# A change to a kernel

A Trainium2 kernel in raw Bass for eight cores. Each change is traced through the code before it is run; then its result is given, and at the end why.

## The inputs

From the reference program:

~~~python
D_MODEL = 1024
BATCH = 8
SEQ = 2048
DEPTH = 4
DEC_BATCH = 128
DEC_SEQ = 4
PAST_LEN = 16384
PAGE_SIZE = 128
EPS = 1e-6
N_A = (DEPTH + 1) // 2
N_B = DEPTH // 2
CHUNK = 128
D_V = 2 * D_MODEL
H_A = 8
HD_A = D_V // H_A
POOL_WINDOWS = (2, 4, 8, 16)
N_POOL_GROUPS = len(POOL_WINDOWS)
GD_B = D_MODEL // N_POOL_GROUPS
POOL_BUF = max(POOL_WINDOWS) - 1
D_FF = 2816
CONV_W = 3
kernel_name = "hybrid_gmlp_pool_convffn_step"
def setup_inputs(seed: int = 0) -> dict:
    key = jax.random.key(seed)
    ks = jax.random.split(key, 20)
    f32 = jnp.float32
    nrm = lambda k, shape, s: jax.random.normal(k, shape, f32) * s
    return {
        "x_prompt": nrm(ks[0], (BATCH, SEQ, D_MODEL), 1.0),
        "x_sample": nrm(ks[1], (DEC_BATCH, DEC_SEQ, D_MODEL), 1.0),
        "state_pool": nrm(ks[2], (N_B, DEC_BATCH, POOL_BUF, D_MODEL), 1.0),
        "state_ffn_conv": nrm(ks[3], (DEPTH, DEC_BATCH, CONV_W - 1, D_FF), 0.5),
        "norm_mix": 1.0 + nrm(ks[4], (DEPTH, D_MODEL), 0.05),
        "norm_ffn": 1.0 + nrm(ks[5], (DEPTH, D_MODEL), 0.05),
        "norm_final": 1.0 + nrm(ks[6], (D_MODEL,), 0.05),
        "w_in_a": nrm(ks[7], (N_A, D_MODEL, 2 * D_V), D_MODEL ** -0.5),
        "g_v_a": 1.0 + nrm(ks[8], (N_A, D_V), 0.05),
        "w_s_a": nrm(ks[9], (N_A, H_A, CHUNK, CHUNK), CHUNK ** -0.5),
        "b_s_a": 1.0 + nrm(ks[10], (N_A, H_A, CHUNK), 0.05),
        "w_out_a": nrm(ks[11], (N_A, D_V, D_MODEL), D_V ** -0.5),
        "w_pool_b": nrm(ks[12], (N_B, N_POOL_GROUPS, GD_B, GD_B), GD_B ** -0.5),
        "scale_b": 1.0 + nrm(ks[13], (N_B, D_MODEL), 0.1),
        "w_gate": nrm(ks[14], (DEPTH, D_MODEL, D_FF), D_MODEL ** -0.5),
        "w_val": nrm(ks[15], (DEPTH, D_MODEL, D_FF), D_MODEL ** -0.5),
        "conv_w": nrm(ks[16], (DEPTH, CONV_W, D_FF), CONV_W ** -0.5),
        "conv_b": nrm(ks[17], (DEPTH, D_FF), 0.01),
        "w_down": nrm(ks[18], (DEPTH, D_FF, D_MODEL), D_FF ** -0.5),
    }
~~~

## The kernel

This version passes the check below. Parts that the changes do not touch are left out, as marked.

~~~python
import numpy as np
from contextlib import ExitStack
import concourse.bass as bass
import concourse.mybir as mybir
from concourse.bass_utils import run_bass_kernel_spmd
F32 = mybir.dt.float32
BF16 = mybir.dt.bfloat16
I32 = mybir.dt.int32
AF = mybir.ActivationFunctionType
ALU = mybir.AluOpType
N_CORES = 8
D = 1024
# ... lines 13 to 17 left out
NG = 2
NP = 1024
NS = 32
NT = NP + NS
TB = [0, 384, 768, 1056]
TW = [384, 384, 288]
KC = 8
# ... lines 25 to 33 left out
def span(c):
    return c * 128, (128 if c < 8 else NS)
def cols(tt):
    return slice(TB[tt], TB[tt + 1])
class Job:
    def __init__(self, name, f):
        self.name = name
        self.f = f
        self.banks = ()
        self.back = ()
    def __getitem__(self, k):
        return self.f[k]
class Plan:
    def __init__(self):
        self.jobs = []
        self.value = {}
        self.num = {}
        self.ready = {}
        self.clock = 0.0
        self.later = []
        self.nlater = 0
        self.tags = set()
# ... lines 56 to 62 stand in the diff
        self.live = []
        self.head = 0
        self.pos = 0
    def up(self, sig, key=None, by=1):
        self.value[sig] = self.value.get(sig, 0) + by
        self.num[sig, key] = self.value[sig]
        return sig, self.value[sig]
    def job(self, name, cost=0.0, **f):
        j = Job(name, f)
        self.jobs.append(j)
        self.clock += cost
        return j
    def at(self, t, fn):
        self.later.append((t, self.nlater, fn))
        self.nlater += 1
        self.later.sort(key=lambda x: (x[0], x[1]))
    def after(self, d, fn):
        self.at(self.clock + d, fn)
# ... lines 81 to 93 left out
    def oldest(self):
        return min((b for b in range(8) if b not in self.held), key=lambda b: self.age[b])
    def oldest_pair(self):
        free = [p for p in PAIRS if p[0] not in self.held and p[1] not in self.held]
# ... lines 98 to 108 stand in the diff
        self.units[key] = self.stream[-1]
    def pump(self):
        while self.pos < len(self.stream):
            u = self.stream[self.pos]
# ... lines 113 to 120 left out
            u["sem"] = f"d_ring{self.pos % NRS}"
# ... lines 122 to 126 left out
            u["landed"] = self.up(u["sem"], u["key"], 16)
            self.live.append(u)
            self.pos += 1
    def ensure(self, key):
        self.pump()
        assert "off" in self.units[key], key
        return self.units[key]
    def release(self, key, signal):
        u = self.units[key]
        u["freed_by"] = signal
# ... lines 137 to 139 left out
def make_plan():
    p = Plan()
    up, after, at = p.up, p.after, p.at
# ... lines 143 to 161 left out
    def load_x(g, c):
        buf, k = ("xq", c - 3) if g == 0 and 3 <= c < 6 else ("xs", c % 3)
        p.job("load_x", g=g, c=c, buf=buf, k=k)
        up(f"d_{buf}{k}", (g, c), 16)
    def h_stat(g, tt):
        p.job("h_stat", g=g, tt=tt)
        for c in range(3 * tt, 3 * tt + 3):
            up("hsq", (g, c))
        up("hst", (g, tt))
    def h_prod(g, tt):
        p.job("h_prod", g=g, tt=tt)
        for c in range(3 * tt, 3 * tt + 3):
            up("hprod", (g, c))
    def h_mm(g, c):
        j = p.job("h_mm", 0.5, g=g, c=c)
        up("hmm", (g, c))
        p.give(j, p.oldest_pair())
        s = up("hcopy", (g, c))
        p.ready[6 * g, c // 3] = s
        p.given_back(j.banks, s)
# ... lines 182 to 184 left out
    def x_turn(g, c, banks=None, stg=False):
        j = p.job("x_turn", 1.15, g=g, c=c, stg=stg)
        s = up("xt", (g, c))
        if stg:
# ... lines 189 to 194 stand in the diff
        p.give(j, p.oldest_pair())
        if g + 1 < NG:
            up("ysq", (g, c))
        p.given_back(j.banks, up("yout", (g, c)))
# ... lines 199 to 201 left out
            up(f"d_y{c % 3}", (g, c), 16)
    def tok_stats(sid, tt, toks, groups, own):
        j = p.job("tok_stats", 0.15 * len(toks), sid=sid, tt=tt, toks=toks, groups=groups, own=own)
        up("tok", (sid, tt))
# ... lines 206 to 215 stand in the diff
            up("ssq", (sid, tt))
            box.append(b)
        def s2():
            p.job("rstd", sid=sid, tt=tt, bank=box[0])
            p.held.remove(box[0])
# ... lines 221 to 231 stand in the diff
            after(d0 + 3.8 + 1.6 * i, lambda i=i: s3(i))
        after(d0 + 8.6, lambda: s3(3))
    def residual(sid, dc, tt, sq, pl=None):
        up("res", (sid, dc, tt))
        if sq and 2 <= dc < 7:
            up("fold", (sid, dc - 1, tt))
        if sq:
            up("sq", (sid, dc, tt))
        if sq == "pool":
            up("xg", (sid, dc, tt))
    def pool_tile(g, l, sid, tt, done):
# ... lines 243 to 246 left out
        def stats():
            toks = [(i, c * 128, span(c)[1]) for i, c in enumerate(chunks)]
            if tt == 2:
                toks.append((3, NP - 15, 47))
            tok_stats(sid, tt, toks, [(128, 0, 3)] if tt < 2 else [(128, 0, 2), (NS, 2, 3), (47, 3, 4)], False)
            if tt == 2:
                p.job("h47", sid=sid, l=l)
                up("h47", sid)
        def z(c, h):
            jb = p.job("z", 0.45, g=g, l=l, sid=sid, tt=tt, c=c, h=h)
            up("z", (sid, c, h))
            p.give(jb, [p.oldest()])
            p.given_back(jb.banks, up("zc", (sid, c, h)))
        def hist():
# ... lines 261 to 270 left out
        def rows():
# ... lines 272 to 296 left out
    def tile_done(g, l, sid, tt, nxt):
        done = lambda: p.tags.add(("h", sid + 1, tt))
# ... lines 299 to 309 left out
        elif nxt == "ffn":
            std_norm(sid, sid + 1, tt, 4 + l, 2.5, (5, 6, 7), done)
        else:
            pool_tile(g, l + 1, sid, tt, done)
# ... lines 314 to 318 left out
    def conv_turn():
        j = p.job("conv_turn", 0.7, n=ncv[0])
        up("cvt", ncv[0])
        p.give(j, [p.oldest()])
        p.given_back(j.banks, up("as0", ncv[0]))
        ncv[0] += 1
    def conv_out(g, l, sid):
# ... lines 326 to 328 left out
        p.give(j, [p.oldest()])
        p.given_back(j.banks, up("cout", sid))
        for ci in range(3):
            up(f"d_cout{ci}", sid, 16)
    def prompt_out(l, sid):
        j = p.job("prompt_out", 0.25, l=l, sid=sid, free=("d_cout0", p.value["d_cout0"]))
        up("pro", sid)
        p.give(j, [p.oldest()])
        p.given_back(j.banks, up("proc", sid))
        up("d_cout0", ("p", sid), 16)
# ... lines 339 to 345 stand in the diff
        for ci in range(3):
            up(f"d_cin{ci}", "pvf", 16)
            up(f"d_cvb{ci}", "pvf", 16)
    def pvf_turn():
        j = p.job("pvf_turn", 0.7)
        up("pvf_t")
        p.give(j, [p.oldest()])
        p.given_back(j.banks, up("pvf"))
    def one(name, sig, by=1):
        def f():
            p.job(name)
            up(sig, None, by)
        return f
# ... lines 359 to 365 left out
    def ws_turn(sid):
        for hb in range(2):
            j = p.job("ws_turn", 0.9, sid=sid, hb=hb)
            stg_free[1] = up("ws", (sid, hb))
            p.give(j, [p.oldest()])
            p.given_back(j.banks, up("wsf", (sid, hb)))
# ... lines 372 to 486 left out
    def ffn(g, l, sid, nxt):
# ... lines 488 to 537 left out
        if nxt == "final":
# ... lines 539 to 542 left out
            if g + 1 < NG:
                def gmix_load():
# ... lines 545 to 552 left out
                def hm(c):
                    h_mm(g + 1, c)
                    if c % 3 == 2:
                        p.tags.add(("h", sid + 1, c // 3))
                after(0.4, gmix_load)
                for c in range(3):
                    after(5.0, lambda c=c: load_x(g + 1, c))
                for t in range(3):
                    after(16.0 + 18.0 * t, lambda t=t: hs(t))
                for c in range(9):
                    after(25.0 + 18.0 * (c // 3) + 3.0 * (c % 3), lambda c=c: hm(c))
        sq = {"final": "fin" if g == NG - 1 else None, "std": "std", "pool": "pool"}[nxt]
# ... lines 565 to 567 left out
        for dc, tt in order:
            u = p.ensure(("D", g, l, dc))
            jb = p.job("d", TW[tt] / 109.0, u=u, l=l, sid=sid, dc=dc, tt=tt, sq=sq)
            s = up("d", (sid, dc, tt))
            p.give(jb, [p.oldest()])
            residual(sid, dc, tt, sq)
            p.given_back(jb.banks, ("res", p.num["res", (sid, dc, tt)]))
# ... lines 575 to 577 left out
                tile_done(g, l, sid, tt, nxt)
            p.tick()
            if dc < nh and tt == 2:
                p.release(("D", g, l, dc), s)
# ... lines 582 to 625 stand in the diff
        p.job("bias_rows")
        stg_free[0] = up("brow")
    at(44.0, bias_rows)
    at(34.0, pvf_load)
    at(110.0, one("carry", "d_carry", 32))
    at(80.0, one("band_load", "d_band", 16))
    at(52.0, pvf_turn)
    sid = 0
# ... lines 634 to 642 left out
def build_program():
# ... lines 644 to 679 left out
    num, ready = plan.num, plan.ready
    def at(sig, key=None):
        return sig, num[sig, key]
    es = ExitStack()
    with es:
# ... lines 685 to 696 left out
        xT, _, _ = alloc("xT", [128, KC, NT], F32)
        ring, _, _ = alloc("ring", [128, RING // 2], BF16)
        ident, _, _ = alloc("ident", [128, 128], F32)
        identB, _, _ = alloc("identB", [128, 128], BF16)
        maskT, _, _ = alloc("maskT", [128, 128], F32)
        onesb, _, _ = alloc("onesb", [128, 128], BF16)
        epsb, _, _ = alloc("epsb", [128, 1], F32)
# ... lines 704 to 712 left out
        rstd, o_rstd, _ = alloc("rstd", [128, NT], F32)
# ... lines 714 to 716 left out
        nwt, _, _ = alloc("nwt", [128, 2], F32)
# ... lines 718 to 722 left out
        hst, _, _ = alloc("hst", [128, 3, 4], F32)
        hB, _, e_hB = alloc("hB", [128, KC, NT], BF16, cursor[0])
# ... lines 725 to 735 left out
        h47, _, e_h47 = alloc("h47", [128, KC, 47], F32, e_sqb)
# ... lines 737 to 743 left out
        xbuf = {"xs": xs, "xq": xq}
# ... lines 745 to 755 left out
        def pair(b, n=1024):
            return psum[:, b * 512:b * 512 + n]
        sem = {s: es.enter_context(nc.semaphore("s_" + s)) for s in plan.value}
# ... lines 759 to 764 left out
            def wait_ge(self, sig, value):
                if self.seen.get(sig, 0) < value:
                    self.h.wait_ge(sem[sig], value)
                    self.seen[sig] = value
        def xs_slot(g, c):
            return ("xq", c - 3) if g == 0 and 3 <= c < 6 else ("xs", c % 3)
# ... lines 771 to 773 left out
        def tensor_program():
            pe = Engine(nc.tensor)
            mm, tr = nc.tensor.matmul, nc.tensor.transpose
            def bank_free(j):
                for s in j.back:
                    pe.wait_ge(*s)
            def h_mm(j):
                g, c = j["g"], j["c"]
                n = span(c)[1]
                pe.wait_ge(*at("identB"))
                pe.wait_ge(*at("hprod", (g, c)))
                bank_free(j)
                pv = pair(j.banks[0]).rearrange("p (k c) -> p k c", c=128)
                for kc in range(KC):
                    i = mm(pv[:, kc, 0:n], lhsT=ht[0:n, c % 3, kc * 128:(kc + 1) * 128], rhs=identB[0:n, 0:n], start=True, stop=True)
                i.then_inc(sem["hmm"], 1)
            def x_turn(j):
                g, c = j["g"], j["c"]
                n = span(c)[1]
                if j["stg"]:
                    src, k = stg, c % 2
                    pe.wait_ge(*at(f"d_x2{k}", (g, c)))
                else:
                    name, k = xs_slot(g, c)
                    src = xbuf[name]
                    pe.wait_ge(*at(f"d_{name}{k}", (g, c)))
                pe.wait_ge(*at("d_ident"))
                bank_free(j)
                pv = pair(j.banks[0]).rearrange("p (k c) -> p k c", c=128)
# ... lines 803 to 808 stand in the diff
                pe.wait_ge(*at("res", (j["sid"], 7, c // 3)))
                bank_free(j)
                pv = pair(j.banks[0])
                for kc in range(KC):
                    i = tr(pv[0:n, kc * 128:(kc + 1) * 128], xT[:, kc, col0:col0 + n], ident[:])
                i.then_inc(sem["yt"], 1)
            def tok_stats(j):
                sid, tt = j["sid"], j["tt"]
                pe.wait_ge(*at("ones", 0))
                pe.wait_ge(*at("fold", (sid, 5, tt)))
                pe.wait_ge(*at("sq", (sid, 7, tt)))
                bank_free(j)
                for i, t0, n in j["toks"]:
                    for kc in (5, 6, 7):
                        ins = mm(bank(j.banks[0], i, i + 1)[0:n, :], lhsT=sq_of(tt, kc, j["own"])[:, t0 - TB[tt]:t0 - TB[tt] + n],
                                 rhs=onesb[:, 0:1], start=(kc == 5), stop=(kc == KC - 1))
                ins.then_inc(sem["tok"], 1)
            def ssq(j):
                sid, tt, dcs = j["sid"], j["tt"], j["dcs"]
# ... lines 828 to 834 stand in the diff
                i.then_inc(sem["ssq"], 1)
            def pvd_turn(j):
                for n in range(4):
                    pe.wait_ge(*at(f"d_vec{n}"))
                pe.wait_ge(*at("d_ident"))
                bank_free(j)
                for kc in range(KC):
                    i = tr(bank(j.banks[0], kc * 16, kc * 16 + 11), stg[0:11, 1, kc * 128:(kc + 1) * 128], ident[0:11, 0:11])
                i.then_inc(sem["pvd_t"], 1)
            def pvf_turn(j):
# ... lines 845 to 847 left out
                bank_free(j)
                for ci, f0, nf in BLOCKS:
                    i = tr(bank(j.banks[0], f0 * 16, (f0 + nf) * 16), cin[0:nf * 16, ci, :], ident[0:nf * 16, 0:nf * 16])
                i.then_inc(sem["pvf_t"], 1)
            def conv_turn(j):
                for ci in range(3):
                    pe.wait_ge(*at(f"d_cin{ci}", j["n"]))
                bank_free(j)
                for ci, f0, nf in BLOCKS:
                    i = tr(bank(j.banks[0], f0 * 16, (f0 + nf) * 16), cin[0:nf * 16, ci, :], ident[0:nf * 16, 0:nf * 16])
                i.then_inc(sem["cvt"], 1)
            def conv_out(j):
                pe.wait_ge(*at("cst", j["sid"]))
                bank_free(j)
# ... lines 862 to 864 left out
            def prompt_out(j):
                pe.wait_ge("mT", num["mTt", (j["sid"], 2)])
# ... lines 867 to 869 left out
            def ws_turn(j):
                pe.wait_ge(*at("d_ws", j["sid"]))
                pe.wait_ge(*at("d_ident"))
# ... lines 873 to 887 left out
            def v(j):
                c, h = j["c"], j["h"]
                col0, n = span(c)
# ... lines 891 to 914 left out
            def s(j):
                sid, c, jj = j["sid"], j["c"], j["j"]
                k = c % 2
                pe.wait_ge(*at("ones", 0))
# ... lines 919 to 969 left out
            def d(j):
                dc, tt = j["dc"], j["tt"]
                w = wview(j["u"])
                pe.wait_ge("mT", num["mTt", (j["sid"], tt)])
# ... lines 974 to 982 left out
            def z(j):
                sid, tt, c, h = j["sid"], j["tt"], j["c"], j["h"]
                col0, n = span(c)
# ... lines 986 to 990 left out
                for q in range(2):
                    for cc in range(2):
                        kc = 4 * h + 2 * q + cc
                        i = mm(bank(j.banks[0], q * 256, (q + 1) * 256)[0:n, :], lhsT=hB[:, kc, col0:col0 + n], rhs=w[:, kc, :], start=(cc == 0), stop=(cc == 1))
                i.then_inc(sem["z"], 1)
            def hist(j):
# ... lines 997 to 1002 left out
                i.then_inc(sem["hist"], 1)
            def rows(j):
                pe.wait_ge(*at("h47", j["sid"]))
                bank_free(j)
                b = j.banks[0]
                for kc in range(KC):
                    i = tr(psum[0:47, b * 512 + kc * 128:b * 512 + (kc + 1) * 128], h47[:, kc, :], ident[:])
                i.then_inc(sem["rows"], 1)
            def po(j):
# ... lines 1012 to 1017 left out
                elif g > 0:
# ... lines 1019 to 1030 left out
                        mms.append((256, NS, wpv[:, 2 * gi + cc, (ec % 2) * 128:(ec % 2 + 1) * 128], pmB[:, 2 * gi + cc, :]))
                pe.wait_ge(*at("d_band"))
                pe.wait_ge(*at("zc", (sid, c0 + 2, ec // 4)))
                bank_free(j)
# ... lines 1035 to 1041 stand in the diff
                if j.name in work:
                    work[j.name](j)
        def scalar_program():
            a = Engine(nc.scalar)
            act = nc.scalar.activation
            squared = [("hsq", 0)]
            def junk_free():
                a.wait_ge(*squared[0])
            def ident_load(j):
                nc.scalar.dma_start(out=ident[:], in_=c_ident).then_inc(sem["d_ident"], 16)
# ... lines 1052 to 1059 stand in the diff
                    a.wait_ge(*at(f"d_{name}{k}", (g, c)))
                    junk_free()
                    act(out=junk[0:n, :], in_=xbuf[name][0:n, k, :], func=AF.Square, scale=1.0 / 32, accum_out=hst[0:n, 0, i:i + 1]).then_inc(sem["hsq"], 1)
                    squared[0] = at("hsq", (g, c))
            def h_mm(j):
                g, c = j["g"], j["c"]
                col0, n = span(c)
                a.wait_ge(*at("hmm", (g, c)))
                pv = pair(j.banks[0]).rearrange("p (k c) -> p k c", c=128)
                act(out=hB[:, :, col0:col0 + n], in_=pv[:, :, 0:n], func=AF.Copy).then_inc(sem["hcopy"], 1)
            def x_turn(j):
# ... lines 1071 to 1078 stand in the diff
                    n = span(c)[1]
                    a.wait_ge(*at("yt", (g, c)))
                    if c >= 4:
                        a.wait_ge(*at("yout", (g, c - 4)))
                    junk_free()
                    squared[0] = at("ysq", (g, c))
                    act(out=junk[0:n, :], in_=pair(j.banks[0])[0:n, :], func=AF.Square, scale=1.0 / 32, accum_out=vstat[0:n, c % 4, 0:1]).then_inc(sem["ysq"], 1)
            def rstd_(j):
# ... lines 1087 to 1089 left out
                a.wait_ge(*at("ones", 1))
                a.wait_ge(*at("ssq", (sid, tt)))
                act(out=rstd[:, cols(tt)], in_=bank(j["bank"], 0, TW[tt]), func=AF.Ln, bias=epsb[:, 0:1], scale=1.0 / D).then_inc(sem["ln"], 1)
                a.wait_ge(*at("ln", (sid, tt)))
                act(out=rstd[:, cols(tt)], in_=rstd[:, cols(tt)], func=AF.Exp, scale=-0.5).then_inc(sem["rstd"], 1)
            def square(sid, dc, tt, out):
                a.wait_ge(*at("res", (sid, dc, tt)))
                act(out=out, in_=xT[:, dc, cols(tt)], func=AF.Square).then_inc(sem["sq"], 1)
            def o(j):
                square(j["sid"], j["dc"], j["tt"], hB[:, j["dc"], cols(j["tt"])])
            def d(j):
                sid, dc, tt, sq = j["sid"], j["dc"], j["tt"], j["sq"]
                if sq in ("std", "fin"):
                    square(sid, dc, tt, hB[:, dc, cols(tt)])
                elif sq == "pool":
# ... lines 1105 to 1108 left out
                    act(out=hB[:, dc, cols(tt)], in_=xT[:, dc, cols(tt)], func=AF.Copy, scale=pvd[:, dc, j["l"] + 1:j["l"] + 2]).then_inc(sem["xg"], 1)
            def po(j):
                square(j["psid"], j["ec"], j["tt"], hB[:, j["ec"], cols(j["tt"])])
            def z(j):
                sid, tt, c, h = j["sid"], j["tt"], j["c"], j["h"]
                col0, n = span(c)
# ... lines 1115 to 1123 left out
            def hist(j):
                a.wait_ge(*at("hist", j["sid"]))
                act(out=pmB[:, :, :], in_=bank(j.banks[0], 0, KC * NS).rearrange("p (k c) -> p k c", c=NS), func=AF.Copy).then_inc(sem["pmB"], 1)
            def rows(j):
# ... lines 1128 to 1130 left out
                a.wait_ge(*at("rows", sid))
                act(out=stg[0:47, 1, :], in_=pair(j.banks[0])[0:47, :], func=AF.Copy, scale=nws[0:47, 2, 3:4]).then_inc(sem["rowc"], 1)
# ... lines 1133 to 1135 left out
            def conv_turn(j):
# ... lines 1137 to 1163 left out
            def v(j):
# ... lines 1165 to 1174 left out
                act(out=junk[0:n, :], in_=vsb[0:n, hs], func=AF.Square, scale=DV ** -0.5, accum_out=vstat[0:n, c % 2, h:h + 1]).then_inc(sem["vsq"], 1)
# ... lines 1176 to 1182 left out
            def v_samp(j):
# ... lines 1184 to 1190 left out
                act(out=junk[:, 0:512], in_=vsb[:, 0:512], func=AF.Square, scale=DV ** -0.5, accum_out=vstat[:, 0, 0:1]).then_inc(sem["vsq"], 1)
            def conv(j):
# ... lines 1193 to 1195 left out
                if ("fold", (sid - 1, 5, 2)) in num:
# ... lines 1197 to 1203 left out
                elif tt == 0:
                    act(out=bank(b, 0, 2), in_=ident[:, 0:2], func=AF.Copy, scale=0.0)
# ... lines 1206 to 1212 left out
                act(out=cb[:, cu, 0:nt], in_=cb[:, cu, 0:nt], func=AF.Silu).then_inc(sem["silu"], 1)
            def cst_(j):
                sid = j["sid"]
                a.wait_ge(*at("cb", (sid, 65)))
# ... lines 1217 to 1223 stand in the diff
                if j.name == "z":
                    last_z[0] = num["zc", (j["sid"], j["c"], j["h"])]
                if j.name in work:
                    work[j.name](j)
        def vector_program():
            v = Engine(nc.vector)
            tt_, ts_, stt, cp = nc.vector.tensor_tensor, nc.vector.tensor_scalar, nc.vector.scalar_tensor_tensor, nc.vector.tensor_copy
# ... lines 1231 to 1237 left out
            def rsqrt(n, k):
                x, y, t = vstat[0:n, k, 2:3], vstat[0:n, k, 3:4], nwt[0:n, 0:1]
                settle()
                step(ts_(out=y.bitcast(I32), in0=x.bitcast(I32), scalar1=-0.5, scalar2=float(0x5F3759DF), op0=ALU.mult, op1=ALU.add))
                for c in (-3.0, -12.0, -768.0):
# ... lines 1243 to 1245 left out
                    step(stt(out=y, in0=t, scalar=c, in1=y, op0=ALU.add, op1=ALU.mult))
                settle()
                return ts_(out=y, in0=y, scalar1=-1.0 / 8192, scalar2=None, op0=ALU.mult)
            def newton(bf, w):
                x, t, y = (bf[:, i, 0:w] for i in range(3))
                settle()
                step(ts_(out=y.bitcast(I32), in0=x.bitcast(I32), scalar1=-0.5, scalar2=float(0x5F3759DF), op0=ALU.mult, op1=ALU.add))
                for c in (-3.0, -12.0, -768.0):
# ... lines 1254 to 1258 left out
                    step(stt(out=y, in0=t, scalar=c, in1=y, op0=ALU.add, op1=ALU.mult))
                settle()
                return ts_(out=y, in0=y, scalar1=-1.0 / 8192, scalar2=None, op0=ALU.mult)
            def identB_(j):
                v.wait_ge(*at("d_ident"))
                cp(out=identB[:], in_=ident[:]).then_inc(sem["identB"], 1)
            def h_stat(j):
                g, tt = j["g"], j["tt"]
                v.wait_ge(*at("hsq", (g, 3 * tt + 2)))
                step(ts_(out=hst[:, 0, 0:3], in0=hst[:, 0, 0:3], scalar1=EPS, scalar2=None, op0=ALU.add))
                newton(hst, 3).then_inc(sem["hst"], 1)
            def h_prod(j):
                g, tt = j["g"], j["tt"]
                v.wait_ge(*at("hst", (g, tt)))
                v.wait_ge(*at("d_gmix", g))
                for i, c in enumerate(range(3 * tt, 3 * tt + 3)):
                    n = span(c)[1]
                    name, k = xs_slot(g, c)
# ... lines 1277 to 1282 stand in the diff
                pv = pair(j.banks[0])[0:n, :]
                if g + 1 < NG:
                    k = c % 4
                    v.wait_ge(*at("ysq", (g, c)))
                    step(ts_(out=vstat[0:n, k, 2:3], in0=vstat[0:n, k, 0:1], scalar1=EPS, scalar2=None, op0=ALU.add))
# ... lines 1288 to 1298 left out
                stt(out=out, in0=pv, scalar=rs, in1=gfin[0:n, :], op0=ALU.mult, op1=ALU.mult).then_inc(sem["yout"], 1)
            def tok_stats(j):
                sid, tt = j["sid"], j["tt"]
                v.wait_ge(*at("msm0"))
                if j["own"] is False and tt > 0:
                    v.wait_ge(*at("zc", (sid, 3 * tt - 1, 1)))
                v.wait_ge(*at("tok", (sid, tt)))
                for n, c0, c1 in j["groups"]:
                    i = ts_(out=nws[0:n, 0, c0:c1], in0=bank(j.banks[0], c0, c1)[0:n, :], scalar1=1.0 / D, scalar2=EPS, op0=ALU.mult, op1=ALU.add)
                i.then_inc(sem["tokin"], 1)
                v.wait_ge(*at("tokin", (sid, tt)))
                newton(nws, j["groups"][-1][2]).then_inc(sem["nws"], 1)
# ... lines 1311 to 1316 stand in the diff
                        op0=ALU.mult, op1=ALU.mult).then_inc(sem["hn"], 1)
            def add(sid, dc, tt, b):
                tt_(out=xT[:, dc, cols(tt)], in0=bank(b, 0, TW[tt]), in1=xT[:, dc, cols(tt)], op=ALU.add).then_inc(sem["res"], 1)
            def fold(sid, dc, tt, where, fin):
                acc = fold_acc(tt, fin)
                mine = sq_of(tt, dc, where)
                v.wait_ge(*at("sq", (sid, dc, tt)))
                if dc == 1:
                    i = tt_(out=acc, in0=sq_of(tt, 0, where), in1=mine, op=ALU.add)
                else:
                    v.wait_ge(*at("fold", (sid, dc - 1, tt)))
                    i = tt_(out=acc if dc < 5 else mine, in0=mine, in1=acc, op=ALU.add)
                i.then_inc(sem["fold"], 1)
            def o(j):
                sid, dc, tt = j["sid"], j["dc"], j["tt"]
                if j["again"]:
                    v.wait_ge(*at("xT", (1, 3 * tt + 2)))
                v.wait_ge(*at("o", (sid, dc, tt)))
                add(sid, dc, tt, j.banks[0])
                if 2 <= dc < 7:
                    fold(sid, dc - 1, tt, True, False)
            def d(j):
                sid, dc, tt, sq = j["sid"], j["dc"], j["tt"], j["sq"]
                v.wait_ge(*at("d", (sid, dc, tt)))
                add(sid, dc, tt, j.banks[0])
                if sq and 2 <= dc < 7:
                    fold(sid, dc - 1, tt, sq != "pool", sq == "fin")
            def h47_(j):
                T0 = NP - 15
                v.wait_ge(*at("res", (j["sid"], 7, 2)))
                tt_(out=h47[:, :, :], in0=xT[:, :, T0:NT], in1=pvd[:, :, j["l"]:j["l"] + 1].broadcast_to([128, KC, 47]), op=ALU.mult).then_inc(sem["h47"], 1)
            def po(j):
                ec, tt, jj = j["ec"], j["tt"], j["j"]
                v.wait_ge(*at("po", (j["sid"], ec, tt)))
                stt(out=xT[:, ec, cols(tt)], in0=bank(j.banks[0], 0, TW[tt]), scalar=pvd[:, ec, 9 + jj:10 + jj], in1=xT[:, ec, cols(tt)],
                    op0=ALU.mult, op1=ALU.add).then_inc(sem["res"], 1)
            def pvd_turn(j):
                v.wait_ge(*at("pvd_t"))
                cp(out=pvd[:, :, 0:11], in_=bank(j.banks[0], 0, 128).rearrange("p (k c) -> p k c", c=16)[:, :, 0:11]).then_inc(sem["pvd"], 1)
            def pvf_turn(j):
# ... lines 1357 to 1366 left out
            def sel_(j):
# ... lines 1368 to 1372 left out
                cp(out=sel[:, 1:4, :], in_=sel[:, 0, :].unsqueeze(1).broadcast_to([128, 3, 32])).then_inc(sem["sel"], 1)
# ... lines 1374 to 1401 left out
            def stat_samp(j):
                sid = j["sid"]
                v.wait_ge(*at("samp", sid))
                ts_(out=vstat[:, 0, 2:3], in0=bank(j.banks[0], 0, 1), scalar1=EPS, scalar2=None, op0=ALU.add).then_inc(sem["sampin"], 1)
# ... lines 1406 to 1418 left out
            def s(j):
                sid, c = j["sid"], j["c"]
                col0, n = span(c)
                v.wait_ge(*at("gelu", (sid, 15, c // 3)))
                v.wait_ge(*at("s", (sid, c)))
                if c < 8:
                    s_in, uv = psum[:, DV:2 * DV].rearrange("p (a b) -> p a b", b=128), UB[:, :, col0:col0 + n]
                else:
                    s_in = psum[:, DV:2 * DV].rearrange("p (u x) -> p u x", x=512)[:, :, 0:4 * NS].rearrange("p u (q t) -> p u q t", t=NS)
                    uv = UB[:, :, col0:col0 + n].rearrange("p (u q) t -> p u q t", q=4)
                tt_(out=uv, in0=s_in, in1=uv, op=ALU.mult).then_inc(sem["su"], 1)
            def conv(j):
# ... lines 1431 to 1436 left out
                step(stt(out=c, in0=bank(b, 1, 1 + npr), scalar=w[1], in1=c, op0=ALU.mult, op1=ALU.add))
                settle()
                i0 = stt(out=c, in0=bank(b, 0, npr), scalar=w[0], in1=c, op0=ALU.mult, op1=ALU.add)
# ... lines 1440 to 1443 left out
                step(stt(out=cv, in0=ASb[:, fc, :, 1:5], scalar=w[1], in1=cv, op0=ALU.mult, op1=ALU.add))
                settle()
                stt(out=cv, in0=ASb[:, fc, :, 0:4], scalar=w[0], in1=cv, op0=ALU.mult, op1=ALU.add)
                cp(out=convhist[:, l, fc, :], in_=bank(b, npr, npr + 2)).then_inc(sem["conv"], 1)
            def prod(j):
                sid, i, fc, tt = j["sid"], j["i"], j["fc"], j["tt"]
                nt, cu = TW[tt], i % 4
# ... lines 1451 to 1457 stand in the diff
                if j.name in work:
                    work[j.name](j)
        def gpsimd_program():
            q = Engine(nc.gpsimd)
            dma = nc.gpsimd.dma_start
            def start(j):
                nc.gpsimd.memset(onesb[:], 1.0).then_inc(sem["ones"], 1)
                nc.gpsimd.memset(epsb[:], EPS).then_inc(sem["ones"], 1)
                nc.gpsimd.memset(hst[:], 1.0).then_inc(sem["ones"], 1)
# ... lines 1467 to 1475 stand in the diff
                    q.wait_ge(*u["freed"])
                src = weights[u["name"]][u["idx"]].rearrange("(k p) f -> p k f", p=128)[:, :, u["c0"]:u["c0"] + u["cw"]]
                dma(out=wview(u), in_=src).then_inc(sem[u["sem"]], 16)
# ... lines 1479 to 1487 left out
            work = dict(start=start, wload=wload, hist_load=hist_load, setup_pool=setup_pool, band_load=band_load)
            for j in plan.jobs:
                if j.name in work:
                    work[j.name](j)
        def sync_program():
            sp = Engine(nc.sync)
# ... lines 1494 to 1496 left out
            def load_x(j):
                g, c, k = j["g"], j["c"], j["k"]
                if g == 0 and c >= 6:
                    sp.wait_ge(*plan.units["U", 0, 0, 0]["landed"])
                    sp.wait_ge(*at("xt", (0, c - 6)))
                elif g > 0 and c < 3:
                    sp.wait_ge("mT", num["mTt", (5, 2)])
                    sp.wait_ge(*at("cvo", 5))
                elif g > 0:
# ... lines 1506 to 1514 stand in the diff
                    dma(out=stg[a:b, 1, :], in_=src).then_inc(sem[f"d_vec{i}"], 16)
            def x_load(j):
                g, c = j["g"], j["c"]
                sp.wait_ge(*j["free"])
                dma(out=stg[0:span(c)[1], c % 2, :], in_=x_rows(g, c)).then_inc(sem[f"d_x2{c % 2}"], 16)
            def y_turn(j):
                g, c = j["g"], j["c"]
                n = span(c)[1]
                dst = y_prompt[g * NP + c * 128:g * NP + c * 128 + 128, :] if c < 8 else y_sample[g * NS:(g + 1) * NS, :]
                sp.wait_ge(*at("yout", (g, c)))
# ... lines 1525 to 1528 left out
            def rows(j):
                jj, sq0 = j["j"], j["g"] * 8
                sp.wait_ge(*at("rowc", j["sid"]))
# ... lines 1532 to 1534 left out
            def conv_load(j):
                r0, n = j["g"] * 16, j["n"]
                if n > 0:
                    sp.wait_ge(*at("cvt", n - 1))
                else:
                    sp.wait_ge(*at("pvf_t"))
                for ci, f0, nf in BLOCKS:
                    dma(out=cin[0:nf * 16, ci, :], in_=state_ffn[j["l"], r0:r0 + 16, f0 * 128:(f0 + nf) * 128].rearrange("r (f c) -> f r c", c=128)).then_inc(sem[f"d_cin{ci}"], 16)
            def conv_out(j):
                r0 = j["g"] * 16
                sp.wait_ge(*at("cout", j["sid"]))
                for ci, f0, nf in BLOCKS:
                    dma(out=conv_sample[j["l"], r0:r0 + 16, f0 * 128:(f0 + nf) * 128].rearrange("r (f c) -> f r c", c=128), in_=cout[0:nf * 16, ci, :]).then_inc(sem[f"d_cout{ci}"], 16)
            def prompt_out(j):
                sp.wait_ge(*at("proc", j["sid"]))
# ... lines 1550 to 1562 left out
                    dma(out=stg[32 * n:32 * n + 1, 0, 512:576].rearrange("o (j h i) -> o j h i", h=8, i=4),
                        in_=b_s_a.rearrange("j (h i) -> j h i", i=128)[:, :, 0:4].unsqueeze(0)).then_inc(sem[f"d_bias{4 + n}"], 16)
            def mask_load(j):
                dma(out=maskT[:], in_=c_maskT).then_inc(sem["d_mask"], 16)
# ... lines 1567 to 1573 stand in the diff
            def ws_load(j):
                sp.wait_ge(*j["free"])
                dma(out=stg[:, 1, :].rearrange("p (h j) -> p h j", j=128), in_=w_s_a[j["j"]].rearrange("h i j -> i h j")).then_inc(sem["d_ws"], 16)
            def msm_load(j):
                sid = j["sid"]
                sp.wait_ge(*at("msm0"))
                if ("msmp", sid - 3) in num:
                    sp.wait_ge(*at("msmp", sid - 3))
                sp.wait_ge(*at("wsf", (sid, 1)))
                for s in range(8):
                    dma(out=msmf[4 * s:4 * s + 4, :, 4 * s:4 * s + 4], in_=wsf[0:4, :, 0:4]).then_inc(sem["d_msm"], 16)
            def v_out(j):
                sr0 = j["g"] * NS
                sp.wait_ge(*at("vout", j["sid"]))
                for u in range(4):
                    dma(out=gmlp_v[j["j"], sr0:sr0 + NS, u * 512:(u + 1) * 512], in_=stg[32 * u:32 * u + 32, 0, 0:512]).then_inc(sem["d_vout"], 16)
            def gfin_load(j):
                sp.wait_ge(*at("hn", (j["sid"], 7, 2)))
                dma(out=gfin[:], in_=norm_final[0].partition_broadcast(128)).then_inc(sem["d_gfin"], 16)
            work = dict(load_x=load_x, gmix_load=gmix_load, vec_load=vec_load, x_load=x_load, y_turn=y_turn, rows=rows, conv_load=conv_load, conv_out=conv_out,
                        prompt_out=prompt_out, pvf_load=pvf_load, carry=carry, bias_load=bias_load, mask_load=mask_load, gvb_load=gvb_load, ws_load=ws_load,
                        msm_load=msm_load, v_out=v_out, gfin_load=gfin_load)
            for j in plan.jobs:
                if j.name in work:
                    work[j.name](j)
            for s, total in plan.value.items():
                if s.startswith("d_"):
                    sp.wait_ge(s, total)
# ... lines 1602 to 1607 left out
def _consts():
    ident = np.eye(128, dtype=np.float32)
# ... lines 1610 to 1629 left out
def make_in_maps(inputs, n_cores=N_CORES):
    f = lambda a: np.ascontiguousarray(np.asarray(a, dtype=np.float32))
    ident, maskT, band = _consts()
# ... lines 1633 to 1644 left out
    sp = f(inputs["state_pool"]); sf = f(inputs["state_ffn_conv"])
# ... lines 1646 to 1654 left out
def assemble(results, n_cores=N_CORES):
# ... lines 1656 to 1661 left out
    cp = np.stack(g("ffn_conv_prompt"), axis=1)
# ... lines 1663 to 1669 left out
~~~

## The check

Each version is built for the chip and then run in the instruction-level simulator with its race detector on. The run must end, and the outputs must be finite and agree with the reference within bounds. A version can fail by a data race, a semaphore race, a deadlock, NaN or inf, wrong values, a read of memory that it has not written, or a refusal by the build. The simulator fills memory that was never written with NaN and refuses most reads of bytes that still belong to an earlier tile.

## Change 1, to the kernel above

~~~diff
--- before.py
+++ after.py
@@ -56,7 +56,7 @@
         self.age = [0] * 8
         self.ages = 0
         self.held = set()
-        self.bank_back = [None] * 8
+        self.bank_back = [()] * 8
         self.units = {}
         self.stream = []
         self.retired = []
@@ -98,11 +98,11 @@
         return min(free, key=lambda p: max(self.age[p[0]], self.age[p[1]]))
     def give(self, j, banks):
         j.banks = tuple(banks)
-        j.back = tuple(self.bank_back[b] for b in banks if self.bank_back[b] is not None)
+        j.back = tuple(s for b in banks for s in self.bank_back[b])
         self.touch(*banks)
-    def given_back(self, banks, signal):
+    def given_back(self, banks, *signals):
         for b in banks:
-            self.bank_back[b] = signal
+            self.bank_back[b] = signals
         self.touch(*banks)
     def unit(self, key, name, idx, c0, cw, nk):
         self.stream.append(dict(key=key, name=name, idx=idx, c0=c0, cw=cw, nk=nk, nb=nk * cw * 2))
@@ -189,6 +189,13 @@
             stg_free[c % 2] = s
         p.give(j, banks or p.oldest_pair())
         p.given_back(j.banks, up("xT", (g, c)))
+    def x_in(g, c):
+        j = p.job("x_in", 1.15, g=g, c=c)
+        up("xt", (g, c))
+        p.give(j, p.oldest_pair())
+        up("xTb", (g, c))
+        up("xsqa", (g, c))
+        p.given_back(j.banks, up("xT", (g, c)), up("xsq", (g, c)))
     def y_turn(g, c, sid):
         j = p.job("y_turn", 1.7, g=g, c=c, sid=sid, free=stg_free[c % 2] if g + 1 < NG else None)
         up("yt", (g, c))
@@ -206,10 +213,10 @@
         p.give(j, [p.oldest()])
         p.given_back(j.banks, up("tokin", (sid, tt)))
         up("nws", (sid, tt))
-    def std_norm(sid, to, tt, gidx, d0, dcs, done):
+    def norm_steps(sid, to, tt, gidx, dcs, done, src=None):
         box = []
         def s1():
-            j = p.job("ssq", 0.16 * len(dcs), sid=sid, tt=tt, dcs=dcs)
+            j = p.job("ssq", 0.16 * len(dcs), sid=sid, tt=tt, dcs=dcs, src=src or ("sq", p.num["sq", (sid, 7, tt)]))
             b = p.oldest()
             p.held.add(b)
             p.give(j, [b])
@@ -221,11 +228,14 @@
             p.given_back(box, up("ln", (sid, tt)))
             up("rstd", (sid, tt))
         def s3(i):
-            p.job("hn", sid=sid, to=to, tt=tt, gidx=gidx, k0=2 * i)
+            p.job("hn", sid=sid, to=to, tt=tt, gidx=gidx, k0=2 * i, of_x=sid[1] if src else None)
             up("hn", (to, 2 * i, tt))
             p.ready[to, tt] = up("hn", (to, 2 * i + 1, tt))
             if i == 3:
                 done()
+        return s1, s2, s3
+    def std_norm(sid, to, tt, gidx, d0, dcs, done, src=None):
+        s1, s2, s3 = norm_steps(sid, to, tt, gidx, dcs, done, src)
         after(d0, s1)
         after(d0 + 1.5, s2)
         for i in range(3):
@@ -339,7 +349,7 @@
     def pvd_turn():
         j = p.job("pvd_turn", 0.0)
         stg_free[1] = up("pvd_t")
-        p.give(j, [7])
+        p.give(j, [p.oldest()])
         p.given_back(j.banks, up("pvd"))
     def pvf_load():
         p.job("pvf_load")
@@ -582,44 +592,37 @@
     p.job("start")
     for k in range(3):
         up("ones", k)
+    up("warm")
     for c in range(3):
         load_x(0, c)
     one("ident_load", "d_ident", 16)()
-    p.job("gmix_load", g=0, sid=0)
-    up("d_gmix", 0, 16)
+    p.job("vec_load")
+    for i in range(4):
+        up(f"d_vec{i}", None, 16)
     for c in range(3, 6):
         load_x(0, c)
     p.pump()
-    p.job("vec_load")
-    for i in range(4):
-        up(f"d_vec{i}", None, 16)
-    one("identB", "identB")()
-    h_stat(0, 0)
-    h_prod(0, 0)
-    h_stat(0, 1)
-    for c in range(3):
-        h_mm(0, c)
-    h_prod(0, 1)
-    for c in range(6):
-        x_turn(0, c)
+    def x_norm(tt):
+        return ("x", 0), 0, tt, 0
+    def x_src(tt):
+        return "xsq", p.num["xsq", (0, 3 * tt + 2)]
+    def first_tag(tt):
+        return lambda: p.tags.add(("h", 0, tt))
+    for tt in range(2):
+        for c in range(3 * tt, 3 * tt + 3):
+            x_in(0, c)
+        if tt == 0:
+            pvd_turn()
+        s1, s2, s3 = norm_steps(*x_norm(tt), range(KC), first_tag(tt), x_src(tt))
+        s1()
+        s2()
+        for i in range(4):
+            s3(i)
     for c in range(6, 9):
         load_x(0, c)
-    h_mm(0, 3)
-    p.tags.add(("h", 0, 0))
-    def first_mm(c):
-        h_mm(0, c)
-        if c % 3 == 2:
-            p.tags.add(("h", 0, c // 3))
-    for c in (4, 5):
-        after(1.2 * (c - 3), lambda c=c: first_mm(c))
-    def third():
-        h_stat(0, 2)
-        h_prod(0, 2)
-    after(8.0, third)
-    for c in range(6, 9):
-        after(16.5 + 1.3 * (c - 6), lambda c=c: first_mm(c))
-        after(20.5 + 1.3 * (c - 6), lambda c=c: x_turn(0, c))
-    at(20.0, pvd_turn)
+        after(7.5 + 1.4 * (c - 6), lambda c=c: x_in(0, c))
+    after(11.0, lambda: std_norm(*x_norm(2), 0.0, range(KC), first_tag(2), x_src(2)))
+    one("identB", "identB")()
     at(22.0, one("setup_pool", "msm0", 2))
     at(30.0, bias_load)
     def bias_rows():
@@ -803,6 +806,17 @@
                 for kc in range(KC):
                     i = tr(pv[:, kc, 0:n], src[0:n, k, kc * 128:(kc + 1) * 128], ident[0:n, 0:n])
                 i.then_inc(sem["xt"], 1)
+            def x_in(j):
+                g, c = j["g"], j["c"]
+                n = span(c)[1]
+                name, k = xs_slot(g, c)
+                pe.wait_ge(*at(f"d_{name}{k}", (g, c)))
+                pe.wait_ge(*at("d_ident"))
+                bank_free(j)
+                pv = pair(j.banks[0]).rearrange("p (k c) -> p k c", c=128)
+                for kc in range(KC):
+                    i = tr(pv[:, kc, 0:n], xbuf[name][0:n, k, kc * 128:(kc + 1) * 128], ident[0:n, 0:n])
+                i.then_inc(sem["xt"], 1)
             def y_turn(j):
                 g, c = j["g"], j["c"]
                 col0, n = span(c)
@@ -828,7 +842,7 @@
                 pe.wait_ge(*at("ones", 0))
                 if len(dcs) < KC:
                     pe.wait_ge(*at("fold", (sid, 5, tt)))
-                pe.wait_ge(*at("sq", (sid, 7, tt)))
+                pe.wait_ge(*j["src"])
                 bank_free(j)
                 for dc in dcs:
                     i = mm(bank(j.banks[0], 0, TW[tt]), lhsT=onesb[:], rhs=hB[:, dc, cols(tt)], start=(dc == dcs[0]), stop=(dc == dcs[-1]))
@@ -1035,7 +1049,7 @@
                 for n, (off, wd, lt, rh) in enumerate(mms):
                     i = mm(bank(j.banks[0], off, off + wd), lhsT=lt, rhs=rh, start=(n == 0), stop=(n == len(mms) - 1), skip_group_check=True)
                 i.then_inc(sem["po"], 1)
-            work = dict(h_mm=h_mm, x_turn=x_turn, y_turn=y_turn, tok_stats=tok_stats, ssq=ssq, pvd_turn=pvd_turn, pvf_turn=pvf_turn, conv_turn=conv_turn,
+            work = dict(h_mm=h_mm, x_turn=x_turn, x_in=x_in, y_turn=y_turn, tok_stats=tok_stats, ssq=ssq, pvd_turn=pvd_turn, pvf_turn=pvf_turn, conv_turn=conv_turn,
                         conv_out=conv_out, prompt_out=prompt_out, ws_turn=ws_turn, u=u, v=v, v_samp=v_samp, stat_samp=stat_samp, s=s, o=o, gate=gate, val=val,
                         d=d, z=z, hist=hist, rows=rows, po=po)
             for j in plan.jobs:
@@ -1052,8 +1066,8 @@
             def h_stat(j):
                 g, tt = j["g"], j["tt"]
                 a.wait_ge(*at("ones", 2))
-                if (g, tt) != (0, 0):
-                    a.wait_ge(*at("hst", (g, tt - 1) if tt else (g - 1, 2)))
+                if tt > 0:
+                    a.wait_ge(*at("hst", (g, tt - 1)))
                 for i, c in enumerate(range(3 * tt, 3 * tt + 3)):
                     n = span(c)[1]
                     name, k = xs_slot(g, c)
@@ -1071,8 +1085,20 @@
                 g, c = j["g"], j["c"]
                 col0, n = span(c)
                 a.wait_ge(*at("xt", (g, c)))
+                a.wait_ge(*at("xT", (0, 8)))
                 pv = pair(j.banks[0]).rearrange("p (k c) -> p k c", c=128)
                 act(out=xT[:, :, col0:col0 + n], in_=pv[:, :, 0:n], func=AF.Copy).then_inc(sem["xT"], 1)
+            def x_in(j):
+                g, c = j["g"], j["c"]
+                col0, n = span(c)
+                a.wait_ge(*at("xt", (g, c)))
+                pv = pair(j.banks[0]).rearrange("p (k c) -> p k c", c=128)
+                act(out=hB[:, 0:4, col0:col0 + n], in_=pv[:, 0:4, 0:n], func=AF.Square).then_inc(sem["xsqa"], 1)
+                a.wait_ge(*at("xTb", (g, c)))
+                act(out=hB[:, 4:8, col0:col0 + n], in_=pv[:, 4:8, 0:n], func=AF.Square).then_inc(sem["xsq"], 1)
+            def start(j):
+                a.wait_ge(*at("ones", 1))
+                act(out=nwt[:, 0:1], in_=epsb[:, 0:1], func=AF.Ln).then_inc(sem["warm"], 1)
             def y_turn(j):
                 g, c = j["g"], j["c"]
                 if g + 1 < NG:
@@ -1217,7 +1243,7 @@
                 a.wait_ge(*at("mT", (sid, 64)))
                 act(out=cst[:, :].rearrange("p (f s r) -> p f s r", s=8, r=2), in_=ASb[:, :, :, 4:6], func=AF.Copy).then_inc(sem["cst"], 1)
             last_z = [0]
-            work = dict(ident_load=ident_load, h_stat=h_stat, h_mm=h_mm, x_turn=x_turn, y_turn=y_turn, rstd=rstd_, o=o, d=d, po=po, z=z, hist=hist, rows=rows,
+            work = dict(start=start, ident_load=ident_load, h_stat=h_stat, h_mm=h_mm, x_turn=x_turn, x_in=x_in, y_turn=y_turn, rstd=rstd_, o=o, d=d, po=po, z=z, hist=hist, rows=rows,
                         zl=zl_copy, conv_turn=conv_turn, conv_out=conv_out, prompt_out=prompt_out, bias_rows=bias_rows, u=u, v=v, vstat=vstat_, v_samp=v_samp,
                         conv=conv, prod=prod, cst=cst_)
             for j in plan.jobs:
@@ -1277,6 +1303,14 @@
                     if c >= 3:
                         v.wait_ge(*at("hmm", (g, c - 3)))
                     stt(out=ht[0:n, i, :], in0=xbuf[name][0:n, k, :], scalar=hst[0:n, 2, i:i + 1], in1=gmix[0:n, :], op0=ALU.mult, op1=ALU.mult).then_inc(sem["hprod"], 1)
+            def x_in(j):
+                g, c = j["g"], j["c"]
+                col0, n = span(c)
+                v.wait_ge(*at("xt", (g, c)))
+                pv = pair(j.banks[0]).rearrange("p (k c) -> p k c", c=128)
+                cp(out=xT[:, 4:8, col0:col0 + n], in_=pv[:, 4:8, 0:n]).then_inc(sem["xTb"], 1)
+                v.wait_ge(*at("xsqa", (g, c)))
+                cp(out=xT[:, 0:4, col0:col0 + n], in_=pv[:, 0:4, 0:n]).then_inc(sem["xT"], 1)
             def y_turn(j):
                 g, c = j["g"], j["c"]
                 n = span(c)[1]
@@ -1311,6 +1345,8 @@
             def hn(j):
                 tt, to = j["tt"], j["to"]
                 v.wait_ge(*at("pvd"))
+                if j["of_x"] is not None:
+                    v.wait_ge(*at("xT", (j["of_x"], 3 * tt + 2)))
                 v.wait_ge(*at("rstd", (j["sid"], tt)))
                 for kc in (j["k0"], j["k0"] + 1):
                     stt(out=hB[:, kc, cols(tt)], in0=xT[:, kc, cols(tt)], scalar=pvd[:, kc, j["gidx"]:j["gidx"] + 1], in1=rstd[:, cols(tt)],
@@ -1451,7 +1487,7 @@
                 v.wait_ge(*at("val", (sid, i)))
                 v.wait_ge(*at("silu", (sid, i)))
                 tt_(out=mT[:, fc, cols(tt)], in0=cb[:, cu, 0:nt], in1=bank(j["bank"], 0, nt), op=ALU.mult).then_inc(sem["mT"], 1)
-            work = dict(identB=identB_, h_stat=h_stat, h_prod=h_prod, y_turn=y_turn, tok_stats=tok_stats, hn=hn, o=o, d=d, h47=h47_, po=po, pvd_turn=pvd_turn,
+            work = dict(identB=identB_, x_in=x_in, h_stat=h_stat, h_prod=h_prod, y_turn=y_turn, tok_stats=tok_stats, hn=hn, o=o, d=d, h47=h47_, po=po, pvd_turn=pvd_turn,
                         pvf_turn=pvf_turn, ws_turn=ws_turn, sel=sel_, spread=spread, vb=vb_, vstat=vstat_, vb_samp=vb_samp, stat_samp=stat_samp, v_out=v_out,
                         s=s, conv=conv, prod=prod)
             for j in plan.jobs:
@@ -1467,9 +1503,7 @@
             def wload(j):
                 u = j["u"]
                 if u["key"] == ("U", 0, 0, 0):
-                    q.wait_ge(*at("d_xs2", (0, 2)))
-                elif u["key"] == ("U", 0, 0, 1):
-                    q.wait_ge(*at("d_xq2", (0, 5)))
+                    q.wait_ge(*at("d_xq1", (0, 4)))
                 elif u["key"] == ("U", 0, 0, 2):
                     q.wait_ge(*plan.units["U", 0, 0, 1]["landed"])
                 if u["freed"]:
@@ -1506,9 +1540,8 @@
                     sp.wait_ge(*at("hprod", (g, c - 3)))
                 dma(out=xbuf[j["buf"]][0:span(c)[1], k, :], in_=x_rows(g, c)).then_inc(sem[f"d_{j['buf']}{k}"], 16)
             def gmix_load(j):
-                if j["g"] > 0:
-                    sp.wait_ge(*at("rows", 4))
-                    sp.wait_ge(*at("po", (4, 7, 2)))
+                sp.wait_ge(*at("rows", 4))
+                sp.wait_ge(*at("po", (4, 7, 2)))
                 dma(out=gmix[:], in_=norm_mix[0].partition_broadcast(128)).then_inc(sem["d_gmix"], 16)
             def vec_load(j):
                 for i, (src, a, b) in enumerate(((norm_mix, 0, 4), (norm_ffn, 4, 8), (norm_final, 8, 9), (scale_b, 9, 11))):
@@ -1567,7 +1600,7 @@
             def gvb_load(j):
                 sid = j["sid"]
                 if sid == 6 or sid == 0:
-                    sp.wait_ge(*at("hmm", (0, 5)))
+                    sp.wait_ge(*at("xt", (0, 5)))
                 if sid > 0:
                     sp.wait_ge(*at("d", (sid - 1, 7, 2)))
                 dma(out=gvb[:], in_=g_v_a[j["j"]].partition_broadcast(128)).then_inc(sem["d_gvb"], 16)
~~~

### Trace

1. Hunks, in order.
- `bank_back` becomes tuples, and `give`/`given_back` carry several signals.
- Plan `x_in` is added: a bank pair; semaphores xt, xTb, xsqa, xT, xsq.
- `std_norm` splits into `norm_steps`; `ssq` gains `src`, `hn` gains `of_x`.
- `pvd_turn` takes `p.oldest()` instead of bank 7.
- Prologue: the g=0 h_stat/h_prod/h_mm/x_turn and gmix_load go. x_in plus a norm with sid `("x", 0)` replace them. `warm` is new, and identB moves later.
- Tensor: `x_in`; `ssq` waits `j["src"]`.
- Scalar: the h_stat wait narrows, x_turn waits xT (0,8), `x_in` and `start` are added.
- Vector: `x_in`; `hn` may wait xT.
- GpSimd: the wload waits change. Sync: gmix_load and gvb_load waits change.

2. Do the tuples of signals stay well formed? Printed callers pass one pair, such as `up("zc", ...)` or `("res", ...)`, so `signals` is a tuple holding one pair. `give` flattens it, and `for s in j.back: pe.wait_ge(*s)` gets (name, value). x_in stores (xT, v) and (xsq, v). The empty tuple replaces None. Direct uses of `bank_back` in left-out lines cannot be judged.

3. PSUM halves in x_in. The pair view has k stride 128 fp32, so kc 0..3 are columns 0..511 (first bank) and kc 4..7 the second.
- Scalar waits xt, squares 0:4, increments xsqa, waits xTb, squares 4:8, increments xsq.
- Vector waits xt, copies 4:8, increments xTb, waits xsqa, copies 0:4, increments xT.
Could both read one bank at once? The Trainium skill makes even two reads of one bank by ScalarE and VectorE an error. In the first phase the banks differ, and each crosses over only after the other's completion count for that bank. No conflict, and neither first action depends on the other, so the pair cannot lock.

4. Bank reuse. Ages start equal: x_in 0, 1, 2 take three pairs, pvd_turn a bank of the fourth, ssq its other bank, which is held until `s2` and returned with ln. x_in 3 takes the oldest pair and waits xT=1 and xsq=1. Those are the last reads on Vector and on Scalar; the earlier reads precede them on the same strict FIFO engines. pvd_turn's bank comes back with pvd, the copy that reads it. Closed.

5. Squares, sum, overwrite. For tt=0, chunks 0..2 fill hB columns 0..383. For tt=2, chunks 6, 7, 8 have widths 128, 128, 32, which fill 768..1055, equal to TW 288. `x_src(tt)` gives xsq values 3, 6, 9. ssq waits that value; xsqa squares come earlier on the same engine. `len(dcs) < KC` is false for range(8), so no fold key is looked up, and `dcs[0]`, `dcs[-1]` work on a range. All eight kc are summed by onesb after ones 0.
Then Ln waits ssq, Exp waits ln, and `hn` waits rstd before overwriting hB. The overwrite therefore follows the PE read of the squares.

6. Does hn have all its inputs? pvd is waited; `pvd[:, kc, 0]` is norm_mix row 0, loaded to stg row 0 by vec_load. xT is waited through `at("xT", (0, 3*tt+2))`, values 3, 6, 9. The last xT copy on Vector follows the xTb one, so both halves are written. rstd holds the inverse root for that tile. `p.ready[0, tt]` becomes the hn signal, the form the other norms already feed their consumers.

7. Semaphore xT now rises from Vector for g=0 and from Scalar for g=1. Could Scalar counts meet a Vector wait? Scalar x_turn first waits `at("xT", (0, 8))`, value 9, so every Vector increment has landed. Values above 9 are Scalar's alone. The other new semaphores have one incrementer each.

8. Third tile timing. The prologue cost is 6·1.15 + 2·1.28 ≈ 9.5. x_in 6, 7, 8 come due at about 17.0, 18.4 and 19.8, the norm at 20.5. `x_src(2)` is inside the lambda, so xsq (0,8) exists by then. For old callers the default `p.num["sq", (sid, 7, tt)]` is now read at `s1` time, after a positive d0 from tile_done; residual has counted sq by then on the printed paths.

9. Loads. load_x 6..8 waits xt (0, c-6); the PE transpose is now the only reader of xs0..2, so the write follows it. It also waits U 0's landing, which waits d_xq1 of (0,4), issued earlier on sync. U 1 loses only a wait on a load's arrival, not on a buffer's release. Every wait points to an earlier job in plan order, so no cycle forms. gvb_load waits xt (0,5) in place of the deleted hmm (0,5): that is the last read of xq, and PE order covers chunks 3 and 4.

10. Removed waits. identB no longer precedes all PE work; h_mm of g=1 waits it by name, and the vector job sits before x_in 6, so PE work that follows later Vector signals is after it. gmix is loaded only for g=1, with h_prod waiting d_gmix of that g. h_stat's dropped hst (0,2) key no longer exists; tt=0 needs only the memset, ones 2. hst has no g=0 writer left besides it.

11. `start` on Scalar writes nwt[:,0:1] from epsb after ones value 2, when epsb is set. Ln of 1e-6 is finite. Vector's later use of nwt follows its xsqa waits, and those follow this act in Scalar order. ident_load on the same queue merely comes after it.

12. rstd is written earlier than before. Its possible aliases through `o_rstd`, and three lines at the head of `rstd_` that see the tuple sid, are left out. gmix of g=1 waits only po (4,7,2), while later norms still use rstd, so gmix should not lie there. Nothing printed conflicts. For the next rstd write, ssq follows folds on Vector that come after these hn reads.

13. Weighing. No printed fault was found. The riskiest access is the two-engine read of one bank pair, closed by the xTb/xsqa crossover together with the two-signal `given_back`. What remains is the left-out code: an ordering comparison on the tuple sid, a lookup of a deleted g=0 key, or an alias of rstd. The forecast is a pass.

Verdict before the run: it passes the check (chance of passing: 77 in 100).

### Result

The version passed the check. It also gave the right result on a Trainium2 chip.

## Why change 1 passed

A near version failed with a data race:

~~~text
RaceCondition: Single-core race (core 0)
READ(xT_43) without proper synchronization with prior op WRITE(xT_43) which is DVE instruction #21, but this READ is only synchronized with DVE instructions through #20.
Prior Instruction I-26969 : DVE TensorCopy out=[dt.float32@xT_43_set+640:[[8448, 128], [1056, 4], [1, 128]]] in=[dt.float32@psum_set+2048:[[4096, 128], [1, 512]]]  update:S[s_xT]++1
[cut]
~~~

From that version to this one:

~~~diff
--- before.py
+++ after.py
@@ -229,5 +229,5 @@
             up("rstd", (sid, tt))
         def s3(i):
-            p.job("hn", sid=sid, to=to, tt=tt, gidx=gidx, k0=2 * i)
+            p.job("hn", sid=sid, to=to, tt=tt, gidx=gidx, k0=2 * i, of_x=sid[1] if src else None)
             up("hn", (to, 2 * i, tt))
             p.ready[to, tt] = up("hn", (to, 2 * i + 1, tt))
@@ -1346,4 +1346,6 @@
                 tt, to = j["tt"], j["to"]
                 v.wait_ge(*at("pvd"))
+                if j["of_x"] is not None:
+                    v.wait_ge(*at("xT", (j["of_x"], 3 * tt + 2)))
                 v.wait_ge(*at("rstd", (j["sid"], tt)))
                 for kc in (j["k0"], j["k0"] + 1):
~~~

The weak place is the norm's read of `xT` on the engine that has just written it. In `x_in`, Vector copies kc 4..7 (`xTb`), waits `xsqa`, then copies kc 0..3 (`xT`). The `hn` wait on `rstd` does not cover that second copy: `rstd` comes through `ssq` from `xsq`, and Scalar's `xsq` square waits only for `xTb`.

The line that holds is `v.wait_ge(*at("xT", (j["of_x"], 3 * tt + 2)))`. The near version lacks it. Its message names a write at `xT_43_set+640`, four rows of kc by 128 columns: chunk 5, kc 0..3, the `xT` copy. Counting Vector work gives six copies, one `pvd`, eight `hn` and six copies, so that copy is the 21st and chunk 5's `xTb` copy the 20th, matching "#21" and "through #20". The part of the message shown does not name the reader; it is likely the first `hn` of tile 1. Tile 0 was likely covered by `pvd`, whose copy follows chunk 2's on Vector.

The rule is in the Trainium skill's Vector page, and the message fits it: program order does not make a same-engine read after write safe. The near version on a chip: not run.

The trace in hindsight. The forecast was right. Step 6 decided it: it quotes the `xT` wait, values 3, 6, 9, and so closes the place where the near version failed, though without saying that `rstd` alone would miss the last copy. Step 3's crossover also holds.

Step 12 is false in "gmix of g=1 waits only po (4,7,2)": `gmix_load` waits `at("rows", 4)` as well as `at("po", (4, 7, 2))`.

Step 12's view of where rstd lies rested on left-out lines and a guess, and step 2 left direct uses of `bank_back` open. The pass settles step 13's doubts for the checked run: the tuple sid, a deleted g=0 key and an rstd alias caused no failure.

To carry over. When a producer is split between two engines, follow the consumer's waits back to each partial write, and give a Vector read of a Vector result its own wait on the last write, or an explicit drain between the two, unless another wait already covers that write.
